# Start-up of the first feed-forward block: token and first weight-unit loads in halves, with matching changes to the split, transpose and matmul order on ACT, DVE and PE

A Trainium2 kernel in raw Bass, reviewed for correctness before it was run.

## The reference

~~~python
import jax, jax.numpy as jnp
from jax import lax
import numpy as np
D_MODEL = 1024
BATCH = 1
SEQ = 256
DEPTH = 2
N_META = 16
D_MIX = D_MODEL
POOL_WIDTH = D_MIX // 4
POOL_WINDOWS = (2, 4, 8, 16)
POOL_GROUP = POOL_WIDTH // len(POOL_WINDOWS)
CONV_WIDTH = D_MIX // 4
CONV_K = 3
GLA_WIDTH = D_MIX // 2
GLA_HEADS = 4
GLA_DV = GLA_WIDTH // GLA_HEADS
GLA_DK = GLA_DV // 2
GLA_KW = GLA_HEADS * GLA_DK
GLA_GATE_RANK = 16
GLA_TAU = 16.0
GLA_CHUNK = 64
D_FF = 2816
FFN_RESID = 0.5
EPS = 1e-6
PROJ_SIZES = (POOL_WIDTH, CONV_WIDTH, CONV_WIDTH, CONV_WIDTH, GLA_KW, GLA_KW, GLA_WIDTH, GLA_GATE_RANK, GLA_WIDTH)
D_PROJ = sum(PROJ_SIZES)
kernel_name = 'hymba_pool_conv_gla_macaron_block'
def rms_norm(x, g):
    xf = x.astype(jnp.float32)
    y = xf * lax.rsqrt(jnp.mean(xf * xf, axis=-1, keepdims=True) + EPS)
    return (y * g.astype(jnp.float32)).astype(x.dtype)
def swiglu(h, w_gate, w_up, w_down):
    return (jax.nn.silu(h @ w_gate) * (h @ w_up)) @ w_down
def pool_mixer(p, w_group, scale):
    B, L, _ = p.shape
    pg = p.reshape(B, L, len(POOL_WINDOWS), POOL_GROUP).astype(jnp.float32)
    csum = jnp.cumsum(pg, axis=1)
    pos = jnp.arange(1, L + 1, dtype=jnp.float32)
    outs = []
    for i, w in enumerate(POOL_WINDOWS):
        ci = csum[:, :, i]
        prev = jnp.pad(ci, ((0, 0), (w, 0), (0, 0)))[:, :L]
        cnt = jnp.minimum(pos, float(w))[None, :, None]
        outs.append((ci - prev) / cnt - pg[:, :, i])
    m = jnp.stack(outs, axis=2).astype(p.dtype)
    y = jnp.einsum('blgc,gcd->blgd', m, w_group)
    return y.reshape(B, L, POOL_WIDTH) * scale
def conv_mixer(gate_b, gate_c, u, w_conv):
    z = gate_c * u
    y = lax.conv_general_dilated(
        z, w_conv[:, None, :].astype(z.dtype), window_strides=(1,),
        padding=[(CONV_K - 1, 0)], dimension_numbers=('NWC', 'WIO', 'NWC'),
        feature_group_count=CONV_WIDTH)
    return gate_b * y
def gla_mixer(q, k, v, g_low, out_gate, w_g2, b_g2, norm_g):
    B, L, _ = q.shape
    out_dtype = q.dtype
    f32 = jnp.float32
    log_a = jax.nn.log_sigmoid((g_low @ w_g2 + b_g2).astype(f32)) / GLA_TAU
    pad_front = (-N_META) % GLA_CHUNK
    Lp = L + pad_front
    n_chunks = Lp // GLA_CHUNK
    def to_chunks(t, d):
        t = jnp.pad(t.astype(f32), ((0, 0), (pad_front, 0), (0, 0)))
        t = t.reshape(B, n_chunks, GLA_CHUNK, GLA_HEADS, d)
        return t.transpose(1, 0, 3, 2, 4)
    qc = to_chunks(q, GLA_DK) * (GLA_DK ** -0.5)
    kc = to_chunks(k, GLA_DK)
    vc = to_chunks(v, GLA_DV)
    gc = to_chunks(log_a, GLA_DK)
    causal = jnp.tril(jnp.ones((GLA_CHUNK, GLA_CHUNK), dtype=bool))
    def step(S, inp):
        qi, ki, vi, gi = inp
        b = jnp.cumsum(gi, axis=2)
        inter = jnp.einsum('bhtd,bhde->bhte', qi * jnp.exp(b), S)
        diff = b[:, :, :, None, :] - b[:, :, None, :, :]
        decay = jnp.exp(jnp.where(causal[:, :, None], diff, -jnp.inf))
        scores = jnp.einsum('bhtd,bhsd,bhtsd->bhts', qi, ki, decay)
        intra = jnp.einsum('bhts,bhse->bhte', scores, vi)
        b_last = b[:, :, -1:, :]
        S = S * jnp.exp(b_last[:, :, 0, :])[..., None] + jnp.einsum(
            'bhsd,bhse->bhde', ki * jnp.exp(b_last - b), vi)
        return S, inter + intra
    S0 = jnp.zeros((B, GLA_HEADS, GLA_DK, GLA_DV), f32)
    _, o = lax.scan(step, S0, (qc, kc, vc, gc))
    o = o.transpose(1, 0, 3, 2, 4).reshape(B, Lp, GLA_HEADS, GLA_DV)[:, pad_front:]
    o = o * lax.rsqrt(jnp.mean(o * o, axis=-1, keepdims=True) + EPS)
    o = o * norm_g.reshape(GLA_HEADS, GLA_DV).astype(f32)
    o = o.reshape(B, L, GLA_WIDTH) * jax.nn.silu(out_gate.astype(f32))
    return o.astype(out_dtype)
def setup_inputs(seed: int = 0) -> dict:
    key = jax.random.key(seed)
    ks = jax.random.split(key, 22)
    f32 = jnp.float32
    nrm = lambda k, shape, s: jax.random.normal(k, shape, f32) * s
    gain = lambda k, shape: 1.0 + 0.02 * jax.random.normal(k, shape, f32)
    return {
        'x': nrm(ks[0], (BATCH, SEQ, D_MODEL), 1.0),
        'meta': nrm(ks[1], (N_META, D_MODEL), 1.0),
        'ffn1_pre': gain(ks[2], (DEPTH, D_MODEL)),
        'ffn1_post': gain(ks[3], (DEPTH, D_MODEL)),
        'ffn1_wg': nrm(ks[4], (DEPTH, D_MODEL, D_FF), D_MODEL ** -0.5),
        'ffn1_wu': nrm(ks[5], (DEPTH, D_MODEL, D_FF), D_MODEL ** -0.5),
        'ffn1_wd': nrm(ks[6], (DEPTH, D_FF, D_MODEL), D_FF ** -0.5),
        'mix_pre': gain(ks[7], (DEPTH, D_MODEL)),
        'mix_post': gain(ks[8], (DEPTH, D_MODEL)),
        'w_in': nrm(ks[9], (DEPTH, D_MODEL, D_PROJ), D_MODEL ** -0.5),
        'pool_w': nrm(ks[10], (DEPTH, len(POOL_WINDOWS), POOL_GROUP, POOL_GROUP), POOL_GROUP ** -0.5),
        'pool_scale': gain(ks[11], (DEPTH, POOL_WIDTH)),
        'conv_w': nrm(ks[12], (DEPTH, CONV_K, CONV_WIDTH), CONV_K ** -0.5),
        'gla_w2': nrm(ks[13], (DEPTH, GLA_GATE_RANK, GLA_KW), GLA_GATE_RANK ** -0.5),
        'gla_b2': nrm(ks[14], (DEPTH, GLA_KW), 0.01),
        'gla_norm': gain(ks[15], (DEPTH, GLA_WIDTH)),
        'w_out': nrm(ks[16], (DEPTH, D_MIX, D_MODEL), D_MIX ** -0.5),
        'ffn2_pre': gain(ks[17], (DEPTH, D_MODEL)),
        'ffn2_post': gain(ks[18], (DEPTH, D_MODEL)),
        'ffn2_wg': nrm(ks[19], (DEPTH, D_MODEL, D_FF), D_MODEL ** -0.5),
        'ffn2_wu': nrm(ks[20], (DEPTH, D_MODEL, D_FF), D_MODEL ** -0.5),
        'ffn2_wd': nrm(ks[21], (DEPTH, D_FF, D_MODEL), D_FF ** -0.5),
    }
def reference(x, meta, ffn1_pre, ffn1_post, ffn1_wg, ffn1_wu, ffn1_wd,
              mix_pre, mix_post, w_in, pool_w, pool_scale, conv_w,
              gla_w2, gla_b2, gla_norm, w_out,
              ffn2_pre, ffn2_post, ffn2_wg, ffn2_wu, ffn2_wd):
    B = x.shape[0]
    h = jnp.concatenate(
        [jnp.broadcast_to(meta.astype(x.dtype)[None], (B, N_META, D_MODEL)), x], axis=1)
    split_idx = np.cumsum(PROJ_SIZES)[:-1].tolist()
    for l in range(DEPTH):
        f = swiglu(rms_norm(h, ffn1_pre[l]), ffn1_wg[l], ffn1_wu[l], ffn1_wd[l])
        h = h + FFN_RESID * rms_norm(f, ffn1_post[l])
        a = rms_norm(h, mix_pre[l])
        proj = a @ w_in[l]
        p_pool, c_b, c_c, c_u, g_q, g_k, g_v, g_low, g_out = jnp.split(proj, split_idx, axis=-1)
        y_pool = pool_mixer(p_pool, pool_w[l], pool_scale[l])
        y_conv = conv_mixer(c_b, c_c, c_u, conv_w[l])
        y_gla = gla_mixer(g_q, g_k, g_v, g_low, g_out, gla_w2[l], gla_b2[l], gla_norm[l])
        mix = jnp.concatenate([y_pool, y_conv, y_gla], axis=-1) @ w_out[l]
        h = h + rms_norm(mix, mix_post[l])
        f = swiglu(rms_norm(h, ffn2_pre[l]), ffn2_wg[l], ffn2_wu[l], ffn2_wd[l])
        h = h + FFN_RESID * rms_norm(f, ffn2_post[l])
    return h[:, N_META:]
_drawn_inputs = setup_inputs
def setup_inputs(seed=0):
    import zlib
    import numpy as np
    out = dict(_drawn_inputs(seed))
    spreads = {}
    factors = {'ffn1_post': 3.232,
     'mix_post': 2.691,
     'pool_scale': 12.181,
     'gla_b2': 8.0,
     'gla_norm': 13.593,
     'ffn2_pre': 4.072,
     'ffn2_post': 16.417}
    for name, (base, spread) in spreads.items():
        noise = np.random.default_rng([zlib.crc32(name.encode()), seed]).standard_normal(out[name].shape)
        drawn = base * np.exp(spread * noise) if base else spread * noise
        out[name] = __import__('jax').numpy.asarray(drawn.astype(out[name].dtype))
    for name, factor in factors.items():
        out[name] = (out[name] * factor).astype(out[name].dtype)
    return out
~~~

## The kernel before

This version passed the check below.

Parts that the change does not touch are left out, as marked.

~~~python
from contextlib import ExitStack
import numpy as np
import concourse.bass as bass
from concourse import mybir
ALU = mybir.AluOpType
ACT = mybir.ActivationFunctionType
F32 = mybir.dt.float32
F32R = mybir.dt.float32r
I32 = mybir.dt.int32
U32 = mybir.dt.uint32
P = 128
NMETA = 16
D = 1024
KT = D // P
FF = 2816
FT = FF // P
GROUPS = FT // 2
HEADS = 4
EPS = 1e-6
RING = 4
UNIT = 2048
DOWN_K = (6, 6, 5, 5)
MAGIC = 1595932649.0
NEWTON = ((1.6819105, 0.70394764), (1.5000005, 0.50000016))
LOG_DECAY_MIN = -50.0
MIX_UNITS = 15
LATE = 4
WARM_START, WARM_BOUNDARY = 11, 6
C_QK = 1024
PROJ = (("glow", 2048, 128), ("v0", 1536, 256), ("pool", 0, 256), ("v1", 1792, 256), ("cb", 256, 256),
        ("cc", 512, 256), ("cu", 768, 256), ("g0", 2064, 256), ("g1", 2320, 256))
OUT = {name: n + 1 for n, name in enumerate(("glow", "qk", "v0", "pool", "v1", "cb", "cc", "cu", "g0", "g1"))}
EVACS = len(OUT)
JOB_BANK = (4, 4, 0, 0, 0, 4, 0, 4)
POOL_WINDOWS = (2, 4, 8, 16)
BASE = 4
LEVELS = (8, 16)
MASKED = 1 + len(LEVELS)
JOBS = MASKED + 5
# ... lines 40 to 53 left out
def trunk(nc, x, meta, ffn1_pre, ffn1_post, ffn1_wg, ffn1_wu, ffn1_wd, mix_pre, mix_post, w_in,
          pool_w, pool_scale, conv_w, gla_w2, gla_b2, gla_norm, w_out,
          ffn2_pre, ffn2_post, ffn2_wg, ffn2_wu, ffn2_wd, consts, out):
    SEQ = x.shape[1]
    T = SEQ + NMETA
    DEPTH = w_in.shape[0]
    TAIL = T - 2 * P
    FFN_UNITS = 2 * GROUPS + 4 * len(DOWN_K)
# ... lines 62 to 73 left out
    NB = len(phases)
    def weights(ph):
        wg, wu, wd = (ffn1_wg, ffn1_wu, ffn1_wd) if ph["kind"] == "ffn1" else (ffn2_wg, ffn2_wu, ffn2_wd)
        tiled = lambda w: w[ph["layer"]].rearrange("(k p) n -> p k n", p=P)
        return tiled(wg), tiled(wu), tiled(wd)
    ctx = ExitStack()
    with ctx:
        def sb(name, shape, dt=F32):
            return ctx.enter_context(nc.sbuf_tensor(name, shape, dt))
        def sem(name):
            return ctx.enter_context(nc.semaphore(name))
# ... lines 85 to 111 left out
        PAD = 16
# ... lines 113 to 128 left out
        laid[0] = 0
        x_tok = place("x_tok", [P, 2, D])
        meta_tok = place("meta_tok", [NMETA, D])
        par_rows = place("par_rows", [P, P])
        out_tok = place("out_tok", [P, 2, D])
# ... lines 134 to 153 left out
        y_tmp = sq_new
        inv_dec = lt
        c_b = lt
        y_head = v
        f_flat = f[:, :, :].rearrange("p k t -> p (k t)")
        n_win = 2 * (PAD + T)
        pool_in, win_a, win_b = (f_flat[:, i * n_win:(i + 1) * n_win].rearrange("p (a t) -> p a t", a=2)
                                 for i in range(3))
        ps = ctx.enter_context(nc.psum_tensor("ps", [P, 8, 512], F32))
        raw_in = [sem(f"raw_in{i}") for i in range(RING)]
        unit_hi = sem("unit_hi")
        unit_lo = sem("unit_lo")
        unit_used = sem("unit_used")
        ident_in = sem("ident_in")
        gain_in = sem("gain_in")
        par_in = sem("par_in")
        masks_in = sem("masks_in")
        mix_in = sem("mix_in")
        x_in = sem("x_in")
        zeroed = sem("zeroed")
        ones_set = sem("ones_set")
        ends_tr = sem("ends_tr")
        staged = [sem(f"staged{i}") for i in range(4)]
        par_ready = sem("par_ready")
        h_ready = sem("h_ready")
        xh_ready = sem("xh_ready")
        xl_ready = sem("xl_ready")
        sq_ready = sem("sq_ready")
        pre_sum = sem("pre_sum")
        ss_pre = sem("ss_pre")
        pre_root = sem("pre_root")
        post_root = sem("post_root")
        eps_set = sem("eps_set")
        r_out = sem("r_out")
        late_scaled = sem("late_scaled")
        dve = sem("dve")
        gate_ready = sem("gate_ready")
# ... lines 191 to 228 left out
        C = {}
# ... lines 230 to 238 left out
        def col(name, layer, i):
            base, per = C[name]
            c = base + layer * per + i
            return par[:, c:c + 1]
        def load_rows(eng, name, src, per, landed):
            r0 = C[name][0]
            if name == "conv_w":
                by_tile = src.rearrange("l j (a p) -> (l j a) p", p=P)
            else:
                by_tile = src.rearrange("l (a p) -> (l a) p", p=P)
            eng.dma_start(par_rows[r0:r0 + DEPTH * per, :], by_tile).then_inc(landed, 16)
        def f32(ap):
            return ap.bitcast(F32)
        def sum_bank(ph):
            return 5 if ph["kind"] == "mix" else 4
        def last_of(ph, what):
            return ph["u0"] + what + 1 + RING
        UP_UNITS = 2 * GROUPS
        MIX_SIZE = [UNIT] * 2 + [1024] + [UNIT] * 12
        @block.sync
        def _(sp):
            def load(slot, value, *copies):
                sp.wait_ge(unit_lo, value)
                for dst, src in copies:
                    sp.dma_start(dst, src).then_inc(raw_in[slot], 16)
            def first_loads():
                sp.dma_start(meta_tok[:, :], meta).then_inc(x_in, 16)
                for tt in range(2):
                    sp.dma_start(x_tok[:, tt], x[0, tt * P:(tt + 1) * P, :]).then_inc(x_in, 16)
                for name, src, per in rows[1:]:
                    load_rows(sp, name, src, per, par_in)
            def constant_loads():
                sp.dma_start(cst[:, P:], consts[:, P:]).then_inc(masks_in, 16)
                sp.dma_start(w2[:, :, :], gla_w2.rearrange("l r n -> r l n")).then_inc(mix_in, 16)
                sp.wait_ge(zeroed, 1)
                for g in range(2):
                    sp.dma_start(wp[g * 64:g * 64 + 64, :, :, g * 64:g * 64 + 64].rearrange("c l a d -> c (l a) d"),
                                 pool_w.rearrange("l (a g) c d -> g c (l a) d", g=2)[g]).then_inc(mix_in, 16)
            for ph in phases:
                u0, layer = ph["u0"], ph["layer"]
                if ph["kind"] != "mix":
                    wg, wu, wd = weights(ph)
                    def up_unit(j, value, cols):
                        slot = (u0 + j) % RING
                        dst = raw[:, slot].rearrange("p (s k n) -> p s k n", s=2, k=4)
                        ks = slice(4 * (j % 2), 4 * (j % 2) + 4)
                        load(slot, value, (dst[:, 0], wg[:, ks, cols]), (dst[:, 1], wu[:, ks, cols]))
                    for j in range(2):
                        up_unit(j, u0 + j + 1, slice(0, 256))
                        if j == 0 and u0 == 0:
                            first_loads()
                        if j == 1 and u0 == 0:
                            constant_loads()
                    with sp.Fori(0, GROUPS // 2) as i:
                        for j in range(4):
                            up_unit(2 + j, i * 4 + (u0 + 2 + j + 1), bass.ds(i * 512 + 256 + 256 * (j // 2), 256))
                    with sp.Fori(0, KT // 2) as i:
                        k0 = 0
                        for j, nk in enumerate(DOWN_K):
                            slot = (u0 + UP_UNITS + j) % RING
                            dst = raw[:, slot, 0:nk * 256].rearrange("p (k n) -> p k n", k=nk)
                            cols = bass.ds(i * 256, 256)
                            load(slot, i * 4 + (u0 + UP_UNITS + j + 1),
                                 (dst[:, 0:3], wd[:, k0:k0 + 3, cols]), (dst[:, 3:nk], wd[:, k0 + 3:k0 + nk, cols]))
                            k0 += nk
                else:
                    wi = w_in[layer].rearrange("(k p) n -> p k n", p=P)
                    wo = w_out[layer].rearrange("(k p) n -> p k n", p=P)
                    def block_unit(j, w, k0, nk, c0, n):
                        slot = (u0 + j) % RING
                        dst = raw[:, slot, 0:nk * n].rearrange("p (k n) -> p k n", k=nk)
                        half = nk // 2
                        load(slot, u0 + j + 1, (dst[:, 0:half], w[:, k0:k0 + half, c0:c0 + n]),
                             (dst[:, half:nk], w[:, k0 + half:k0 + nk, c0:c0 + n]))
                    block_unit(0, wi, 0, 4, C_QK, 512)
                    block_unit(1, wi, 4, 4, C_QK, 512)
                    for j, (_, c0, n) in enumerate(PROJ):
                        block_unit(2 + j, wi, 0, 8, c0, n)
                    for j in range(4):
                        block_unit(11 + j, wo, 4 * (j % 2), 4, 512 * (j // 2), 512)
            for n, (half, tt) in enumerate(((0, 0), (0, 1), (1, 0), (1, 1))):
                cols = slice(half * 512, half * 512 + 512)
                sp.wait_ge(staged[n], 1)
                sp.dma_start(out[0, tt * P:(tt + 1) * P, cols], out_tok[:, tt, cols]).then_inc(done_out, 16)
            sp.wait_ge(done_out, 64)
        @block.scalar
        def _(act):
            dummies = iter(range(tables.shape[1]))
            def load_table(function):
                n = next(dummies)
                act.activation(tables[:, n:n + 1], ones[:, 0:1], function)
            act.dma_start(cst[:, 0:P], consts[:, 0:P]).then_inc(ident_in, 16)
            load_rows(act, *rows[0], gain_in)
            act.wait_ge(ones_set, 1)
            load_table(ACT.Copy)
            def high(slot, n, arrived, free):
                act.wait_ge(raw_in[slot], arrived)
                act.wait_ge(unit_used, free)
                act.activation(w_hi[:, slot, 0:n], raw[:, slot, 0:n], ACT.Copy).then_inc(unit_hi, 1)
            def high_unit(u, n):
                high(u % RING, n, 32 * (u // RING + 1), u + 1)
            def split_h(bnd, gain, layer, t0):
                for kk in range(KT):
                    act.wait_ge(h_ready, 8 * bnd + kk + 1)
                    act.activation(x_hi[:, kk, t0:T], h[:, kk, t0:T], ACT.Copy,
                                   scale=col(gain, layer, kk)).then_inc(xh_ready, 1)
                    act.activation(f[:, kk, t0:T], h[:, kk, t0:T], ACT.Square).then_inc(sq_ready, 1)
            def pair_evac(blk, pair, bank, t0, sem_, count):
                src = ps[:, bank:bank + 2, 0:T - t0]
                if pair < 3:
                    act.wait_ge(sem_, count)
                    if pair == 2:
                        act.wait_ge(sq_sum, 3 * blk + 1)
                    dst = sq_acc if pair == 0 else sq_new
                    act.activation(dst[:, :, t0:T], src, ACT.Square).then_inc(sq_pair, 1)
                else:
                    act.wait_ge(sq_sum, 3 * blk + 2)
                    act.wait_ge(tile_done, blk + 1)
                    act.activation(sq_new[:, 0, t0:T], src[:, 0], ACT.Square).then_inc(sq_pair, 1)
                    act.wait_ge(sem_, count)
                    act.activation(sq_new[:, 1, t0:T], src[:, 1], ACT.Square).then_inc(sq_pair, 1)
                act.activation(f[:, 2 * pair:2 * pair + 2, t0:T], src, ACT.Copy).then_inc(pair_out, 1)
            def high_x(kk):
                act.wait_ge(h_ready, kk + 1)
                act.activation(x_hi[:, kk, :], h[:, kk, :], ACT.Copy, scale=col("ffn1_pre", 0, kk)).then_inc(xh_ready, 1)
            high_unit(0, UNIT)
            act.wait_ge(par_ready, 1)
            for kk in range(KT):
                high_x(kk)
            high_unit(1, UNIT)
            for kk in range(KT):
                act.activation(f[:, kk, :], h[:, kk, :], ACT.Square).then_inc(sq_ready, 1)
            act.wait_ge(eps_set, 1)
            load_table(ACT.Sqrt)
            for ph in phases:
                u0, layer, bnd, t0 = ph["u0"], ph["layer"], ph["b"], ph["t_in"]
                if bnd:
                    split_h(bnd, {"ffn1": "ffn1_pre", "mix": "mix_pre", "ffn2": "ffn2_pre"}[ph["kind"]], layer, t0)
                for u in range(3 if bnd else 2, RING):
                    high_unit(u0 + u, UNIT)
                def pre_rms():
                    act.wait_ge(ss_pre, bnd + 1)
                    act.activation(ms[:, t0:T], ps[:, sum_bank(ph), 0:T - t0], ACT.Sqrt, bias=eps[:, :],
                                   scale=1.0 / D).then_inc(pre_root, 1)
                if ph["kind"] != "mix":
                    fi = ph["f"]
                    def group(parity, ua, i4, i32, idx, dst, first=False):
                        if first and bnd == 0:
                            pre_rms()
                        high(ua % RING, UNIT, i32 + 32 * (ua // RING + 1), i4 + (ua + 1))
                        if first and bnd:
                            pre_rms()
                        if first:
                            load_table(ACT.Silu)
                        act.wait_ge(gate_ready, idx)
                        act.activation(gate[:, parity, :, t0:T], gate[:, parity, :, t0:T], ACT.Silu)\
                           .then_inc(silu_done, 1)
                        high((ua + 1) % RING, UNIT, i32 + 32 * ((ua + 1) // RING + 1), i4 + (ua + 2))
                        act.wait_ge(hid_mul, idx)
                        act.activation(dst, up[:, parity, :, t0:T], ACT.Copy).then_inc(hid_hi_ready, 1)
                    group(0, u0 + RING, 0, 0, GROUPS * fi + 1, hid_hi[:, 0:2, t0:T], first=True)
                    with act.Fori(0, GROUPS // 2) as i:
# ... lines 401 to 404 left out
                    for pair in range(KT // 2):
# ... lines 406 to 408 left out
                        for j in range(4):
                            u = d0 + 4 * pair + j + RING
                            if not last_pair:
                                high_unit(u, DOWN_K[j] * 256)
                            elif j < 3 and bnd < NB - 1:
                                high_unit(u, UNIT)
                        pair_evac(bnd, pair, 4 + 2 * (pair % 2), t0, unit_used, last_of(ph, UP_UNITS + 4 * pair + 3))
                else:
                    m, t1 = ph["m"], ph["t_out"]
                    def ahead(j):
                        high_unit(u0 + j + RING, MIX_SIZE[j + RING] if j + RING < MIX_UNITS else UNIT)
                    def decays(j):
                        act.wait_ge(dec_arg, JOBS * m + j + 1)
# ... lines 422 to 463 left out
                    act.activation(v_tok[:, 0:2, :], ps[:, 4:6, :], ACT.Copy)
                    act.activation(v_tok[0:TAIL, 2, :], ps[0:TAIL, 6, :], ACT.Copy).then_inc(act_out, 1)
                    decays(2)
                    ahead(6)
# ... lines 468 to 486 left out
                    load_table(ACT.Silu)
                    act.wait_ge(unit_used, last_of(ph, 10))
                    def high_y(n, kk, src):
                        act.wait_ge(y_ready, 8 * m + n)
                        act.activation(x_hi[:, kk, :], src, ACT.Copy).then_inc(y_hi, 1)
                    for kk in range(4):
                        high_y(4, kk, (y_tmp if kk < 2 else c_cu)[:, kk % 2, :])
# ... lines 494 to 515 left out
        def _(v_):
# ... lines 517 to 521 left out
            def low(slot, n, count):
                v_.wait_ge(unit_hi, count)
                v_.tensor_tensor(w_lo[:, slot, 0:n], raw[:, slot, 0:n], f32(w_hi[:, slot, 0:n]), ALU.subtract)\
                  .then_inc(unit_lo, 1)
            def low_unit(u, n):
                low(u % RING, n, u + 1)
            def rsqrt(src, n, mean, tmp, dst):
                c = mark(v_.tensor_scalar(mean, src, 1.0 / n, EPS, ALU.mult, ALU.add))
                v_.wait_ge(dve, c)
                c = mark(v_.tensor_scalar(dst.bitcast(I32), mean.bitcast(I32), -0.5, MAGIC, ALU.mult, ALU.add))
                for plus, minus in NEWTON:
                    v_.wait_ge(dve, c)
                    c = mark(v_.tensor_tensor(tmp, dst, dst, ALU.mult))
                    v_.wait_ge(dve, c)
                    c = mark(v_.scalar_tensor_tensor(tmp, tmp, -minus, mean, ALU.mult, ALU.mult))
                    v_.wait_ge(dve, c)
                    c = mark(v_.scalar_tensor_tensor(dst, tmp, plus, dst, ALU.add, ALU.mult))
                v_.wait_ge(dve, c)
            def tok(r, a, t0):
                return r[:, t0:T].unsqueeze(1).to_broadcast([P, a, T - t0])
            def new_h(bnd, post, pre, layer, layer_pre, t0, final):
                def low_x(kk):
                    v_.wait_ge(xh_ready, 8 * bnd + kk + 1)
                    v_.scalar_tensor_tensor(x_lo[:, kk, t0:T], h[:, kk, t0:T], col(pre, layer_pre, kk),
                                            f32(x_hi[:, kk, t0:T]), ALU.mult, ALU.subtract).then_inc(xl_ready, 1)
                c = {}
                def scale(kk, n):
# ... lines 549 to 551 left out
                def add(kk):
                    if final and kk >= LATE:
                        v_.wait_ge(late_scaled, (kk - LATE) // 2 + 1)
                    else:
                        v_.wait_ge(dve, c[kk])
                    v_.scalar_tensor_tensor(h[:, kk, t0:T], f[:, kk, t0:T], col(post, layer, kk),
                                            h[:, kk, t0:T], ALU.mult, ALU.add).then_inc(h_ready, 1)
                for kk in range(KT):
                    if kk < 2:
                        scale(kk, 1)
                    elif kk % 2 == 0 and not (final and kk >= LATE):
                        scale(kk, 2)
                    if kk > 1 and not final:
                        low_x(kk - 2)
                    add(kk)
                if not final:
                    low_x(KT - 2)
                    low_x(KT - 1)
            def other_parameters():
                v_.wait_ge(ends_tr, 1 + KT + 1)
                c = mark(v_.tensor_copy(par[:, n_first:n_rows], ps[:, 6, T + n_first:T + n_rows]))
                v_.wait_ge(dve, c)
                for name in ("ffn1_post", "ffn2_post"):
                    cs = slice(C[name][0], C[name][0] + DEPTH * KT)
                    last = v_.tensor_scalar(par[:, cs], par[:, cs], 0.5, None, ALU.mult)
                c = mark(last)
                v_.wait_ge(dve, c)
                v_.sem_inc(par_ready, 1)
            v_.memset(ones[:, :], 1.0).then_inc(ones_set, 1)
            v_.memset(eps[:, :], EPS).then_inc(eps_set, 1)
            for _ in range(RING):
                v_.sem_inc(unit_lo, 1)
            v_.sem_inc(up_evac, 1)
            v_.sem_inc(up_evac, 1)
            low_unit(0, UNIT)
            v_.wait_ge(ends_tr, 1)
            v_.tensor_copy(par[:, 0:n_first], ps[:, 7, T:T + n_first]).then_inc(par_ready, 1)
            def low_x(kk):
                v_.wait_ge(xh_ready, kk + 1)
                v_.scalar_tensor_tensor(x_lo[:, kk, :], h[:, kk, :], col("ffn1_pre", 0, kk),
                                        f32(x_hi[:, kk, :]), ALU.mult, ALU.subtract).then_inc(xl_ready, 1)
            for kk in range(KT):
                v_.wait_ge(ends_tr, kk + 2)
                v_.tensor_copy(h[:, kk, :], ps[:, kk, 0:T]).then_inc(h_ready, 1)
            for kk in range(KT - 1):
                low_x(kk)
            low_unit(1, UNIT)
            low_x(KT - 1)
            POST = {"ffn1": "ffn1_post", "mix": "mix_post", "ffn2": "ffn2_post"}
            PRE = {"ffn1": "ffn1_pre", "mix": "mix_pre", "ffn2": "ffn2_pre"}
            for ph in phases:
                u0, layer, bnd, t0 = ph["u0"], ph["layer"], ph["b"], ph["t_in"]
                low_unit(u0 + (3 if bnd else 2), UNIT)
                def pre_rms():
                    v_.wait_ge(pre_root, bnd + 1)
                    c = mark(v_.reciprocal(r_pre[:, t0:T], ms[:, t0:T]))
                    v_.wait_ge(dve, c)
                def sum_squares(pair, ts):
                    v_.wait_ge(sq_pair, 5 * bnd + pair + 1)
                    v_.tensor_tensor(sq_acc[:, :, ts:T], sq_acc[:, :, ts:T], sq_new[:, :, ts:T], ALU.add)\
                      .then_inc(sq_sum, 1)
                    if pair == 2:
                        v_.wait_ge(sq_sum, 3 * bnd + 2)
                        v_.tensor_tensor(sq_acc[:, 0, ts:T], sq_acc[:, 0, ts:T], sq_acc[:, 1, ts:T], ALU.add)\
                          .then_inc(sq_sum, 1)
                if ph["kind"] != "mix":
                    fi = ph["f"]
                    def group(parity, ua, i4, idx, first=False):
                        if first and bnd == 0:
                            other_parameters()
                            pre_rms()
                            low_unit(3, UNIT)
                        low(ua % RING, UNIT, i4 + (ua + 1))
                        if first and bnd:
                            pre_rms()
                        v_.wait_ge(unit_used, i4 + (ua + 2))
                        v_.wait_ge(hid_lo_ready, idx)
                        bank = 4 * parity
                        v_.tensor_tensor(gate[:, parity, :, t0:T], ps[:, bank:bank + 2, 0:T - t0],
                                         tok(r_pre, 2, t0), ALU.mult).then_inc(gate_ready, 1)
                        v_.tensor_tensor(up[:, parity, :, t0:T], ps[:, bank + 2:bank + 4, 0:T - t0],
                                         tok(r_pre, 2, t0), ALU.mult).then_inc(up_evac, 1)
                        low((ua + 1) % RING, UNIT, i4 + (ua + 2))
                    group(0, u0 + RING, 0, GROUPS * fi + 1, first=True)
                    with v_.Fori(0, GROUPS // 2) as i:
# ... lines 637 to 639 left out
                    for pair in range(KT // 2):
                        last_pair = pair == KT // 2 - 1
                        for j in range(4):
                            u = d0 + 4 * pair + j + RING
                            if not last_pair:
                                low_unit(u, DOWN_K[j] * 256)
                            elif j < 3 and bnd < NB - 1:
                                low_unit(u, UNIT)
                        if pair in (1, 2):
                            sum_squares(pair, t0)
                    t_end = t0
                else:
                    m, t_end = ph["m"], ph["t_out"]
                    def ahead(j):
                        low_unit(u0 + j + RING, MIX_SIZE[j + RING] if j + RING < MIX_UNITS else UNIT)
                    def by_block(x_, bs, n):
                        return x_[:, :, 0:n].rearrange("p a (n s) -> p a n s", s=bs)
                    def exponents(j):
# ... lines 658 to 676 left out
                        else:
# ... lines 678 to 680 left out
                            v_.tensor_tensor(d[:, :, 2 * P:T], b[:, :, 2 * P:T], ref.to_broadcast([P, 2, TAIL]),
                                             ALU.subtract).then_inc(dec_arg, 1)
                    def keys_of(j):
                        if j == 0:
# ... lines 685 to 710 left out
                    def low_y(n, kk, src):
                        v_.wait_ge(y_hi, 8 * m + n)
                        v_.tensor_tensor(x_lo[:, kk, :], src, f32(x_hi[:, kk, :]), ALU.subtract).then_inc(y_lo, 1)
                    def out_of_psum(name, dst, bank, n_tiles=2, used=None):
                        if used is not None:
                            v_.wait_ge(unit_used, last_of(ph, used))
                        ins = v_.tensor_tensor(dst, ps[:, bank:bank + n_tiles, 0:T], tok(r_pre, n_tiles, 0), ALU.mult)
                        ins.then_inc(m_evac, 1)
                    ahead(0)
                    ahead(1)
                    pre_rms()
                    v_.wait_ge(unit_used, last_of(ph, 2))
                    v_.tensor_tensor(glow, ps[0:NMETA, 4, 0:T], r_pre[0:NMETA, :], ALU.mult).then_inc(m_evac, 1)
                    v_.wait_ge(m_cleared, m + 1)
# ... lines 725 to 841 left out
        def _(pool):
# ... lines 843 to 846 left out
            for ph in phases:
                bnd, t0 = ph["b"], ph["t_in"]
                one = pre_acc[:, 0:1]
                for n, (dst, a0, a1, tiles) in enumerate((
                        (pre_acc, f[:, 0:2], f[:, 2:4], 4), (pre_acc, pre_acc, f[:, 4:6], 6),
                        (one, one, pre_acc[:, 1:2], 6), (one, one, f[:, 6:7], 7), (one, one, f[:, 7:8], 8))):
                    pool.wait_ge(sq_ready, 8 * bnd + tiles)
                    if n:
                        pool.wait_ge(pre_sum, 5 * bnd + n)
                    pool.tensor_tensor(dst[:, :, t0:T], a0[:, :, t0:T], a1[:, :, t0:T], ALU.add).then_inc(pre_sum, 1)
                if ph["kind"] != "mix":
                    fi = ph["f"]
# ... lines 859 to 931 left out
        def _(pe):
            def mm3(out_, wh, wl, xh, xl, first, last):
                pe.matmul(out_, wh, xh, start=first, stop=False)
                pe.matmul(out_, wh, xl, start=False, stop=False)
                return pe.matmul(out_, wl, xh, start=False, stop=last)
            def unit(slot, count, view, k_list, m_list, bank, xs, t0, k_first, k_last, high=None, low=None,
                     m_sets=None, after=None, before_last=None, at=-1):
                pe.wait_ge(unit_lo, count)
                xh, xl = xs
                m_sets = m_sets or [m_list]
                def low_part(kk, kg, ms_):
                    pe.wait_ge(*low(kg))
                    for mm in ms_:
                        last = pe.matmul(ps[:, bank + mm, 0:T - t0], view(w_hi, kk, mm), xl[:, kg, t0:T],
                                         start=False, stop=kg == k_last)
                    return last
                for n, ms_ in enumerate(m_sets):
                    for kk, kg in enumerate(k_list):
                        if before_last and n == len(m_sets) - 1 and kk == at % len(k_list):
                            before_last()
                        outs = [ps[:, bank + mm, 0:T - t0] for mm in ms_]
                        if high:
                            pe.wait_ge(*high(kg))
                        for o, mm in zip(outs, ms_):
                            if not high:
                                last = mm3(o, view(w_hi, kk, mm), view(w_lo, kk, mm), xh[:, kg, t0:T], xl[:, kg, t0:T],
                                           kg == k_first, kg == k_last)
                            else:
                                pe.matmul(o, view(w_hi, kk, mm), xh[:, kg, t0:T], start=kg == k_first, stop=False)
                                pe.matmul(o, view(w_lo, kk, mm), xh[:, kg, t0:T], start=False, stop=False)
                        if high and kk:
                            low_part(kk - 1, kg - 1, ms_)
                    if high:
                        last = low_part(kk, kg, ms_)
                    if after and n < len(m_sets) - 1 and after[n] is not None:
                        last.then_inc(after[n], 1)
                last.then_inc(unit_used, 1)
            def up_view(slot):
                def view(w, kk, mm):
                    tiles = w[:, slot].rearrange("p (s k n) -> p s k n", s=2, k=4)
                    return tiles[:, mm // 2, kk, (mm % 2) * P:(mm % 2 + 1) * P]
                return view
            def k_view(slot, nk, n):
                def view(w, kk, mm):
                    return w[:, slot, 0:nk * n].rearrange("p (k n) -> p k n", k=nk)[:, kk, mm * P:(mm + 1) * P]
                return view
            def sum_h(ph, t0):
                pe.wait_ge(pre_sum, 5 * ph["b"] + 5)
# ... lines 980 to 983 left out
                    pe.wait_ge(sq_sum, 3 * blk + 3)
                else:
                    pe.wait_ge(sq_pair, 5 * blk + 3 + part)
                src = sq_new[:, part - 1, t0:T] if part else sq_acc[:, 0, t0:T]
                ins = pe.matmul(ps[:, 3, 0:T - t0], ones[:, 0:P], src, start=part == 0, stop=part == 2)
                if part == 2:
                    ins.then_inc(ss_post, 1)
            def stay_warm(bank, products):
                for _ in range(products):
                    pe.matmul(ps[:, bank, 0:T], ones[:, 0:P], ones[:, :], start=True, stop=True)
            for _ in range(RING):
                pe.sem_inc(unit_used, 1)
            pe.wait_ge(ones_set, 1)
            stay_warm(0, WARM_START)
            pe.wait_ge(ident_in, 16)
            pe.wait_ge(gain_in, 16)
            pe.transpose(ps[:, 7, T:T + n_first], par_rows[0:n_first, :], ident[0:n_first, 0:n_first])\
              .then_inc(ends_tr, 1)
            pe.wait_ge(x_in, 48)
            for kk in range(KT):
                if kk == KT - 1:
                    pe.wait_ge(par_ready, 1)
                pe.transpose(ps[:, kk, 0:NMETA], meta_tok[:, kk * P:(kk + 1) * P], ident[0:NMETA, 0:NMETA])
                for tt in range(2):
                    last = pe.transpose(ps[:, kk, NMETA + tt * P:NMETA + (tt + 1) * P],
                                        x_tok[:, tt, kk * P:(kk + 1) * P], ident)
                last.then_inc(ends_tr, 1)
            pe.wait_ge(h_ready, 4)
            for ph in phases:
                u0, layer, bnd, t0 = ph["u0"], ph["layer"], ph["b"], ph["t_in"]
                xs = (x_hi, x_lo)
                x_waits = dict(high=lambda kg: (xh_ready, 8 * bnd + kg + 1), low=lambda kg: (xl_ready, 8 * bnd + kg + 1))
                if ph["kind"] != "mix":
                    fi = ph["f"]
                    def group(parity, ja, i4, idx, before_last=None, **waits):
                        pe.wait_ge(up_evac, idx)
                        for j in range(2):
                            u = u0 + ja + j
                            unit(u % RING, i4 + (u + 1 + RING), up_view(u % RING), range(4 * j, 4 * j + 4), range(4),
                                 4 * parity, xs, t0, 0, KT - 1, before_last=before_last if j else None, **waits)
                    def before_last():
                        if bnd == 0:
                            pe.wait_ge(par_in, 16 * (len(rows) - 1))
                            pe.wait_ge(h_ready, KT)
                            pe.transpose(ps[:, 6, T:T + n_rows], par_rows[0:n_rows, :], ident[0:n_rows, 0:n_rows])\
                              .then_inc(ends_tr, 1)
                        sum_h(ph, t0)
                    group(0, 0, 0, GROUPS * fi + 1, before_last=before_last, **x_waits)
                    pe.wait_ge(pre_root, bnd + 1)
                    if bnd == 0:
                        pe.wait_ge(par_ready, 2)
                    with pe.Fori(0, GROUPS // 2) as i:
                        for g in (1, 2):
                            group(g % 2, 2 * g, i * 4, i * 2 + (GROUPS * fi + g + 1))
                    d0 = u0 + UP_UNITS
                    hid = (hid_hi, hid_lo)
                    pe.wait_ge(up_evac, GROUPS * fi + GROUPS + 1)
                    def hid_tile(kg):
                        return (hid_lo_ready, GROUPS * fi + kg // 2 + 1 + 2)
                    for pair in range(KT // 2):
# ... lines 1044 to 1046 left out
                        for j, nk in enumerate(DOWN_K):
                            u = d0 + 4 * pair + j
                            kw = {}
                            if pair == 0:
                                kw = dict(high=hid_tile, low=hid_tile)
                            if pair == 3 and j == 3:
                                sum_f(bnd, t0, 0)
                                kw = dict(m_sets=[[0], [1]], after=[tile_done], before_last=lambda: sum_f(bnd, t0, 1))
                            unit(u % RING, u + 1 + RING, k_view(u % RING, nk, 256), range(k0, k0 + nk), range(2),
                                 4 + 2 * (pair % 2), hid, t0, 0, FT - 1, **kw)
                            k0 += nk
                    sum_f(bnd, t0, 2)
                else:
# ... lines 1060 to 1176 left out
                    wait_out("g1")
                    y_waits = dict(high=lambda kg: (y_hi, 8 * m + kg + 1), low=lambda kg: (y_lo, 8 * m + kg + 1))
                    out_unit(11, 0, **y_waits)
                    out_unit(12, 0, **y_waits)
# ... lines 1181 to 1186 left out
            for half in range(2):
                for tt in range(2):
                    for kk in range(4 * half, 4 * half + 4):
                        pe.wait_ge(h_ready, 8 * NB + kk + 1)
                        last = pe.transpose(ps[:, 2 * tt + half, (kk % 4) * P:(kk % 4 + 1) * P],
                                            h[:, kk, NMETA + tt * P:NMETA + (tt + 1) * P], ident)
                    last.then_inc(ends_tr, 1)
_INS = ["x", "meta", "ffn1_pre", "ffn1_post", "ffn1_wg", "ffn1_wu", "ffn1_wd", "mix_pre", "mix_post", "w_in",
        "pool_w", "pool_scale", "conv_w", "gla_w2", "gla_b2", "gla_norm", "w_out",
        "ffn2_pre", "ffn2_post", "ffn2_wg", "ffn2_wu", "ffn2_wd"]
def kernel(**inputs):
# ... lines 1198 to 1202 left out
    args = [nc.dram_tensor(n, a.shape, mybir.dt.from_np(a.dtype), kind="ExternalInput").ap()
            for n, a in arrays.items()]
    out = nc.dram_tensor("out", inputs["x"].shape, F32, kind="ExternalOutput").ap()
# ... lines 1206 to 1209 left out
~~~

## The change

The change shortens the time before the first useful matmuls. The token rows arrive in column halves from two issuing queues, and weight unit 0 arrives in two halves of two k-tiles each, with its own semaphores for the first half. ACT and DVE split each weight half into high and low parts between the token tiles. PE transposes only the first four token tiles, starts unit 0 on the first two k-tiles, transposes the other four tiles into banks 4 to 7, and then finishes the unit.

~~~diff
--- before.py
+++ after.py
@@ -168,9 +168,12 @@
         gain_in = sem("gain_in")
         par_in = sem("par_in")
         masks_in = sem("masks_in")
         mix_in = sem("mix_in")
-        x_in = sem("x_in")
+        x_in = [sem(f"x_in{i}") for i in range(2)]
+        first_in = sem("first_in")
+        first_hi = sem("first_hi")
+        first_lo = sem("first_lo")
         zeroed = sem("zeroed")
         ones_set = sem("ones_set")
         ends_tr = sem("ends_tr")
         staged = [sem(f"staged{i}") for i in range(4)]
@@ -260,15 +263,21 @@
             def load(slot, value, *copies):
                 sp.wait_ge(unit_lo, value)
                 for dst, src in copies:
                     sp.dma_start(dst, src).then_inc(raw_in[slot], 16)
-            def first_loads():
-                sp.dma_start(meta_tok[:, :], meta).then_inc(x_in, 16)
-                for tt in range(2):
-                    sp.dma_start(x_tok[:, tt], x[0, tt * P:(tt + 1) * P, :]).then_inc(x_in, 16)
+            def first_unit():
+                wg, wu, _ = weights(phases[0])
+                dst = raw[:, 0].rearrange("p (s k n) -> p s k n", s=2, k=4)
+                sp.dma_start(meta_tok[:, :], meta).then_inc(x_in[0], 16)
+                for half in range(2):
+                    cols, ks = slice(half * 512, half * 512 + 512), slice(2 * half, 2 * half + 2)
+                    landed = raw_in[0] if half else first_in
+                    sp.dma_start(x_tok[:, 0, cols], x[0, 0:P, cols]).then_inc(x_in[half], 16)
+                    sp.dma_start(dst[:, 0, ks], wg[:, ks, 0:256]).then_inc(landed, 16)
+                    sp.dma_start(dst[:, 1, ks], wu[:, ks, 0:256]).then_inc(landed, 16)
+            def constant_loads():
                 for name, src, per in rows[1:]:
                     load_rows(sp, name, src, per, par_in)
-            def constant_loads():
                 sp.dma_start(cst[:, P:], consts[:, P:]).then_inc(masks_in, 16)
                 sp.dma_start(w2[:, :, :], gla_w2.rearrange("l r n -> r l n")).then_inc(mix_in, 16)
                 sp.wait_ge(zeroed, 1)
                 for g in range(2):
@@ -283,11 +292,12 @@
                         dst = raw[:, slot].rearrange("p (s k n) -> p s k n", s=2, k=4)
                         ks = slice(4 * (j % 2), 4 * (j % 2) + 4)
                         load(slot, value, (dst[:, 0], wg[:, ks, cols]), (dst[:, 1], wu[:, ks, cols]))
                     for j in range(2):
-                        up_unit(j, u0 + j + 1, slice(0, 256))
                         if j == 0 and u0 == 0:
-                            first_loads()
+                            first_unit()
+                        else:
+                            up_unit(j, u0 + j + 1, slice(0, 256))
                         if j == 1 and u0 == 0:
                             constant_loads()
                     with sp.Fori(0, GROUPS // 2) as i:
                         for j in range(4):
@@ -328,8 +338,11 @@
                 n = next(dummies)
                 act.activation(tables[:, n:n + 1], ones[:, 0:1], function)
             act.dma_start(cst[:, 0:P], consts[:, 0:P]).then_inc(ident_in, 16)
             load_rows(act, *rows[0], gain_in)
+            for half in range(2):
+                cols = slice(half * 512, half * 512 + 512)
+                act.dma_start(x_tok[:, 1, cols], x[0, P:2 * P, cols]).then_inc(x_in[half], 16)
             act.wait_ge(ones_set, 1)
             load_table(ACT.Copy)
             def high(slot, n, arrived, free):
                 act.wait_ge(raw_in[slot], arrived)
@@ -360,11 +373,23 @@
                 act.activation(f[:, 2 * pair:2 * pair + 2, t0:T], src, ACT.Copy).then_inc(pair_out, 1)
             def high_x(kk):
                 act.wait_ge(h_ready, kk + 1)
                 act.activation(x_hi[:, kk, :], h[:, kk, :], ACT.Copy, scale=col("ffn1_pre", 0, kk)).then_inc(xh_ready, 1)
-            high_unit(0, UNIT)
+            def first_high(half):
+                tiles = lambda w: w[:, 0].rearrange("p (s k n) -> p s k n", s=2, k=4)[:, :, 2 * half:2 * half + 2]
+                if half:
+                    act.wait_ge(raw_in[0], 32)
+                else:
+                    act.wait_ge(first_in, 32)
+                act.activation(tiles(w_hi), tiles(raw), ACT.Copy).then_inc(unit_hi if half else first_hi, 1)
             act.wait_ge(par_ready, 1)
-            for kk in range(KT):
+            for kk in range(2):
+                high_x(kk)
+            first_high(0)
+            for kk in range(2, 4):
+                high_x(kk)
+            first_high(1)
+            for kk in range(4, KT):
                 high_x(kk)
             high_unit(1, UNIT)
             for kk in range(KT):
                 act.activation(f[:, kk, :], h[:, kk, :], ACT.Square).then_inc(sq_ready, 1)
@@ -582,21 +607,36 @@
             for _ in range(RING):
                 v_.sem_inc(unit_lo, 1)
             v_.sem_inc(up_evac, 1)
             v_.sem_inc(up_evac, 1)
-            low_unit(0, UNIT)
+            def first_low(half):
+                tiles = lambda w: w[:, 0].rearrange("p (s n) -> p s n", s=2)[:, :, 512 * half:512 * half + 512]
+                if half:
+                    v_.wait_ge(unit_hi, 1)
+                else:
+                    v_.wait_ge(first_hi, 1)
+                v_.tensor_tensor(tiles(w_lo), tiles(raw), f32(tiles(w_hi)), ALU.subtract)\
+                  .then_inc(unit_lo if half else first_lo, 1)
             v_.wait_ge(ends_tr, 1)
             v_.tensor_copy(par[:, 0:n_first], ps[:, 7, T:T + n_first]).then_inc(par_ready, 1)
             def low_x(kk):
                 v_.wait_ge(xh_ready, kk + 1)
                 v_.scalar_tensor_tensor(x_lo[:, kk, :], h[:, kk, :], col("ffn1_pre", 0, kk),
                                         f32(x_hi[:, kk, :]), ALU.mult, ALU.subtract).then_inc(xl_ready, 1)
-            for kk in range(KT):
+            def copy_h(kk):
                 v_.wait_ge(ends_tr, kk + 2)
                 v_.tensor_copy(h[:, kk, :], ps[:, kk, 0:T]).then_inc(h_ready, 1)
-            for kk in range(KT - 1):
-                low_x(kk)
+            for kk in range(4):
+                copy_h(kk)
+            first_low(0)
+            low_x(0)
+            low_x(1)
+            first_low(1)
+            for kk in range(4, KT):
+                copy_h(kk)
+                low_x(kk - 2)
             low_unit(1, UNIT)
+            low_x(KT - 2)
             low_x(KT - 1)
             POST = {"ffn1": "ffn1_post", "mix": "mix_post", "ffn2": "ffn2_post"}
             PRE = {"ffn1": "ffn1_pre", "mix": "mix_pre", "ffn2": "ffn2_pre"}
             for ph in phases:
@@ -998,18 +1038,42 @@
             pe.wait_ge(ident_in, 16)
             pe.wait_ge(gain_in, 16)
             pe.transpose(ps[:, 7, T:T + n_first], par_rows[0:n_first, :], ident[0:n_first, 0:n_first])\
               .then_inc(ends_tr, 1)
-            pe.wait_ge(x_in, 48)
-            for kk in range(KT):
+            def transpose_x(kk):
                 if kk == KT - 1:
                     pe.wait_ge(par_ready, 1)
                 pe.transpose(ps[:, kk, 0:NMETA], meta_tok[:, kk * P:(kk + 1) * P], ident[0:NMETA, 0:NMETA])
                 for tt in range(2):
                     last = pe.transpose(ps[:, kk, NMETA + tt * P:NMETA + (tt + 1) * P],
                                         x_tok[:, tt, kk * P:(kk + 1) * P], ident)
                 last.then_inc(ends_tr, 1)
-            pe.wait_ge(h_ready, 4)
+            pe.wait_ge(x_in[0], 48)
+            for kk in range(4):
+                transpose_x(kk)
+            def first_unit():
+                view = up_view(0)
+                pe.wait_ge(h_ready, 4)
+                for half in range(2):
+                    if half:
+                        pe.wait_ge(unit_lo, 1 + RING)
+                    else:
+                        pe.wait_ge(first_lo, 1)
+                    for kk in range(2 * half, 2 * half + 2):
+                        pe.wait_ge(xh_ready, kk + 1)
+                        for mm in range(4):
+                            pe.matmul(ps[:, mm, 0:T], view(w_hi, kk, mm), x_hi[:, kk, :], start=kk == 0, stop=False)
+                            pe.matmul(ps[:, mm, 0:T], view(w_lo, kk, mm), x_hi[:, kk, :], start=False, stop=False)
+                    if half == 0:
+                        pe.wait_ge(x_in[1], 32)
+                        for kk in range(4, KT):
+                            transpose_x(kk)
+                    for kk in range(2 * half, 2 * half + 2):
+                        pe.wait_ge(xl_ready, kk + 1)
+                        for mm in range(4):
+                            last = pe.matmul(ps[:, mm, 0:T], view(w_hi, kk, mm), x_lo[:, kk, :], start=False,
+                                             stop=False)
+                last.then_inc(unit_used, 1)
             for ph in phases:
                 u0, layer, bnd, t0 = ph["u0"], ph["layer"], ph["b"], ph["t_in"]
                 xs = (x_hi, x_lo)
                 x_waits = dict(high=lambda kg: (xh_ready, 8 * bnd + kg + 1), low=lambda kg: (xl_ready, 8 * bnd + kg + 1))
@@ -1018,8 +1082,11 @@
                     def group(parity, ja, i4, idx, before_last=None, **waits):
                         pe.wait_ge(up_evac, idx)
                         for j in range(2):
                             u = u0 + ja + j
+                            if u == 0 and not j and waits:
+                                first_unit()
+                                continue
                             unit(u % RING, i4 + (u + 1 + RING), up_view(u % RING), range(4 * j, 4 * j + 4), range(4),
                                  4 * parity, xs, t0, 0, KT - 1, before_last=before_last if j else None, **waits)
                     def before_last():
                         if bnd == 0:
~~~

## The check

The check is the build for the chip, then a run in the instruction-level simulator with its race detector on. The run must end, and the outputs must be finite and agree with the reference within bounds. The ways it can end:

A. it passes
B. a data race: two accesses to the same memory (SBUF, PSUM or DRAM) that nothing orders, a PSUM bank conflict among them
C. a semaphore race: a wait that different increments can meet, or an increment or clear that is not ordered with a wait and can change what the wait sees
D. deadlock or hang: instructions wait on each other for ever, whether the build finds the cycle, the simulator stops, or the run times out
E. NaN or inf turns up in an output or on the way
F. wrong values: finite, but they differ from the reference by more than the check allows
G. a read of memory that was never written or still holds another tile's data, or an access out of bounds
H. the build refuses the kernel: no space, an operand or instruction that the hardware rules do not allow, or a check of the builder such as low-precision accumulation
I. the chip stops the program with an error

## The review, before the run

**Load counts.** `x_in[0]` gets 16 from `meta_tok`, 16 from SP's half 0 and 16 from ACT's half 0, so 48. `x_in[1]` gets 16 + 16 = 32. PE waits for exactly these totals, so two queues sharing a semaphore cannot satisfy a wait early. Tiles 0–3 read columns 0–511 and tiles 4–7 read 512–1023, which matches the halves.

Half 0 of the weights puts 32 on `first_in`; half 1 puts 32 on `raw_in[0]`. Unit 4 then expects 64 on `raw_in[0]`, which is 32 + 32. SP loads unit 4 only at `unit_lo` >= 5, after `first_low(1)`. `first_low(0)` precedes that on the same in-order engine; the old code already relies on a later increment covering an earlier instruction (`v_tok`, `other_parameters`).

**Ring counters.** `unit_hi` rises once for unit 0 (`first_high(1)`), `unit_lo` once (`first_low(1)`, reaching 5) and `unit_used` once (end of `first_unit`, reaching 5). Later waits keep their meaning: `low_unit(1)` needs `unit_hi` 2, PE's unit 1 needs `unit_lo` 6, and DVE's first evacuation needs `unit_used` 6. The dropped `unit_used` and `unit_lo` waits for unit 0 were met by initial increments and guarded nothing.

**Deadlock trace.**
- PE: tiles 0–3, `h_ready` 4, `first_lo` 1, `xh_ready` 1–2, `x_in[1]`, tiles 4–7, `xl_ready` 1–2, `unit_lo` 5, `xh_ready` 3–4, `xl_ready` 3–4.
- ACT: `high_x` 0–1, `first_high(0)`, `high_x` 2–3, `first_high(1)`, `high_x` 4–7, unit 1.
- DVE: `copy_h` 0–3, `first_low(0)`, `low_x` 0–1, `first_low(1)`, then `copy_h(kk)` with `low_x(kk - 2)`, unit 1, `low_x` 6–7.

The tightest link is `low_x(2)`, which sits behind `copy_h(4)` and `ends_tr` 6. PE issues transposes 4–7 before waiting for any `xl_ready`, so this closes. `first_low(1)` needs `high_x(3)`, hence `h_ready` 4, which is already given. No cycle.

**PSUM.** Unit 0 writes banks 0–3 after `pe.wait_ge(h_ready, 4)`, when DVE has emptied them. The late transposes touch banks 4–7 only, so they do not clear the open groups; the Trainium skill's PSUM page limits the clear to the output's own bank. Tile 7 still waits for `par_ready` before touching bank 7. Bank 4 is reused by `sum_h` and bank 6 by the parameter transpose only after `h_ready` 8. `start=kk == 0` is set once per bank, before everything else; unit 1 begins at `kg` 4 and carries the stop at `kg` 7.

**Weight halves.** ACT's view selects k-tiles `2h:2h+2` for each s. DVE's view selects columns `512h:512h+512` of each s. With 256 columns per tile these are the same bytes. PE reads half 0 after `first_lo`, which follows `first_hi` and `first_in`; half 1 follows `unit_lo`. Slot 0 of `w_hi` is rewritten only after `unit_used` 5. The patterns have at most three free dimensions.

**Same-engine hazards.** `low_x(kk)` reads `h` written by DVE, but `xh_ready` passes through ACT's `h_ready` wait. `par` is ordered by `par_ready` in the same way.

**Branch in `group`.** `u == 0 and not j and waits` holds only in phase 0's first group; looped groups have `ja` >= 2. `first_unit` uses the whole T, consistent with the full-width `x_hi` and `x_lo` written there.

**Numerics.** The same three products are accumulated; only the order differs.

**Least trust.** `x_tok` comes from a placed region whose overlays are not shown, and its second half is now read while `x_lo` is being written. `x_lo` serves both block kinds, so it is unlikely to share that region. Intermediates such as `gate` and `f` are written only after transposes 4–7, through `unit_used` 6 or `h_ready` 8.

Chances: A 89%, B 4%, C 2%, D 2%, E 0.5%, F 1%, G 0.5%, H 1%, I 0%.

Forecast: A.

## The result

The version passed the check. It also gave the right result on a Trainium2 chip.

## An earlier try

An earlier version of this change failed with a data race:

~~~text
RaceCondition: Single-core race (core 0)
WRITE(raw) without proper synchronization with prior op READ(raw) which is DVE instruction #8, but this WRITE is only synchronized with DVE instructions through #7. The current op is SDMA packets on HWDGE queue of SP (qSPDynamicHW) engines 0,1,2,3,4,5,6,7,8,9,10,11,12,13,14,15 (#26 on engine 0).
Prior Instruction I-1691 : DVE TensorTensor wait:S[first_hi]>=1 out=[dt.float32r@w_lo_set:[[8192, 128], [1024, 2], [1, 512]]] in=[dt.float32@raw_set:[[8192, 128], [1024, 2], [1, 512]], dt.float32@w_hi_set:[[8192, 128], [1024, 2], [1, 512]]] op=AluOpType.subtract  update:S[first_lo]++1
Current Instruction I-136 :  SP DMACopy out=[dt.float32@raw_set:[[8192, 128], [256, 4], [1, 256]], R64[SP_bcreg0_lo:SP_bcreg0_hi]] in=[dt.float32@in_ffn1_wg_set:R[SP_tmp_134][[2816, 128], [360448, 4], [1, 256]], R64[SP_bcreg0_lo:SP_bcreg0_hi]] queue=qSPDynamicHW mode=Copy oob_is_err=True cce_op=AluOpType.bypass single_packet=False ant_dge_precooked=True  update:S[raw_in0]+=16
~~~

From that version to this one:

~~~diff
--- before.py
+++ after.py
@@ -374,27 +374,26 @@
             def high_x(kk):
                 act.wait_ge(h_ready, kk + 1)
                 act.activation(x_hi[:, kk, :], h[:, kk, :], ACT.Copy, scale=col("ffn1_pre", 0, kk)).then_inc(xh_ready, 1)
             def first_high(half):
                 tiles = lambda w: w[:, 0].rearrange("p (s k n) -> p s k n", s=2, k=4)[:, :, 2 * half:2 * half + 2]
                 if half:
                     act.wait_ge(raw_in[0], 32)
                 else:
                     act.wait_ge(first_in, 32)
-                act.activation(tiles(w_hi), tiles(raw), ACT.Copy).then_inc(first_hi, 1)
+                act.activation(tiles(w_hi), tiles(raw), ACT.Copy).then_inc(unit_hi if half else first_hi, 1)
             act.wait_ge(par_ready, 1)
             for kk in range(2):
                 high_x(kk)
             first_high(0)
             for kk in range(2, 4):
                 high_x(kk)
             first_high(1)
-            act.sem_inc(unit_hi, 1)
             for kk in range(4, KT):
                 high_x(kk)
             high_unit(1, UNIT)
             for kk in range(KT):
                 act.activation(f[:, kk, :], h[:, kk, :], ACT.Square).then_inc(sq_ready, 1)
             act.wait_ge(eps_set, 1)
             load_table(ACT.Sqrt)
             for ph in phases:
                 u0, layer, bnd, t0 = ph["u0"], ph["layer"], ph["b"], ph["t_in"]
@@ -605,36 +604,39 @@
                 v_.sem_inc(par_ready, 1)
             v_.memset(ones[:, :], 1.0).then_inc(ones_set, 1)
             v_.memset(eps[:, :], EPS).then_inc(eps_set, 1)
             for _ in range(RING):
                 v_.sem_inc(unit_lo, 1)
             v_.sem_inc(up_evac, 1)
             v_.sem_inc(up_evac, 1)
             def first_low(half):
                 tiles = lambda w: w[:, 0].rearrange("p (s n) -> p s n", s=2)[:, :, 512 * half:512 * half + 512]
-                v_.wait_ge(first_hi, half + 1)
-                v_.tensor_tensor(tiles(w_lo), tiles(raw), f32(tiles(w_hi)), ALU.subtract).then_inc(first_lo, 1)
+                if half:
+                    v_.wait_ge(unit_hi, 1)
+                else:
+                    v_.wait_ge(first_hi, 1)
+                v_.tensor_tensor(tiles(w_lo), tiles(raw), f32(tiles(w_hi)), ALU.subtract)\
+                  .then_inc(unit_lo if half else first_lo, 1)
             v_.wait_ge(ends_tr, 1)
             v_.tensor_copy(par[:, 0:n_first], ps[:, 7, T:T + n_first]).then_inc(par_ready, 1)
             def low_x(kk):
                 v_.wait_ge(xh_ready, kk + 1)
                 v_.scalar_tensor_tensor(x_lo[:, kk, :], h[:, kk, :], col("ffn1_pre", 0, kk),
                                         f32(x_hi[:, kk, :]), ALU.mult, ALU.subtract).then_inc(xl_ready, 1)
             def copy_h(kk):
                 v_.wait_ge(ends_tr, kk + 2)
                 v_.tensor_copy(h[:, kk, :], ps[:, kk, 0:T]).then_inc(h_ready, 1)
             for kk in range(4):
                 copy_h(kk)
             first_low(0)
             low_x(0)
             low_x(1)
             first_low(1)
-            v_.sem_inc(unit_lo, 1)
             for kk in range(4, KT):
                 copy_h(kk)
                 low_x(kk - 2)
             low_unit(1, UNIT)
             low_x(KT - 2)
             low_x(KT - 1)
             POST = {"ffn1": "ffn1_post", "mix": "mix_post", "ffn2": "ffn2_post"}
             PRE = {"ffn1": "ffn1_pre", "mix": "mix_pre", "ffn2": "ffn2_pre"}
             for ph in phases:
@@ -1046,19 +1048,22 @@
                                         x_tok[:, tt, kk * P:(kk + 1) * P], ident)
                 last.then_inc(ends_tr, 1)
             pe.wait_ge(x_in[0], 48)
             for kk in range(4):
                 transpose_x(kk)
             def first_unit():
                 view = up_view(0)
                 pe.wait_ge(h_ready, 4)
                 for half in range(2):
-                    pe.wait_ge(first_lo, half + 1)
+                    if half:
+                        pe.wait_ge(unit_lo, 1 + RING)
+                    else:
+                        pe.wait_ge(first_lo, 1)
                     for kk in range(2 * half, 2 * half + 2):
                         pe.wait_ge(xh_ready, kk + 1)
                         for mm in range(4):
                             pe.matmul(ps[:, mm, 0:T], view(w_hi, kk, mm), x_hi[:, kk, :], start=kk == 0, stop=False)
                             pe.matmul(ps[:, mm, 0:T], view(w_lo, kk, mm), x_hi[:, kk, :], start=False, stop=False)
                     if half == 0:
                         pe.wait_ge(x_in[1], 32)
                         for kk in range(4, KT):
                             transpose_x(kk)
~~~

## Which parts matter

Each of these was run through the same check:

- the change without its part at lines 1011 to 1022 (from `pe.wait_ge(h_ready, 4)`) of the kernel before: deadlocked ("DeadlockException: Deadlock detected! / simulate(): machine quiescent with 28 timeline(s) still parked — deadlock: /   core 0 I-1682: parked on SemWait { wait: SyncWait { sync_type: semaphore, id: 119, ant_name: Some("ends_tr"), wait_mode: sem_ge_imm, wait_value: Some(2), wait_reg: None }, receive_overhead_ns: 7 }")

## Why

**Reuse of raw slot 0.** The earlier try decides this place. It kept `first_lo` on both halves of `first_low` and then raised `unit_lo` with a bare `v_.sem_inc(unit_lo, 1)`.

SP's loop loads unit 4 into slot 0. In the first trip, with `j` = 2 and `u0` = 0, `up_unit(2 + j, i * 4 + (u0 + 2 + j + 1), ...)` waits for `unit_lo` >= 5. Four initial increments plus the bare one gave exactly 5.

The detector reported that SP's write was "only synchronized with DVE instructions through #7", while the read of `raw` was DVE instruction #8. Counting from 1 and leaving out the bare increments, the printed DVE instructions are two memsets, the copy into `par`, `copy_h(0)` to `copy_h(3)` (#4 to #7), then `first_low(0)` as #8. A path that carries #7 is visible: ACT's `high_x(3)` waits for `h_ready` 4, and the next `first_high(1)` released DVE. Nothing carried the end of #8.

The Trainium skill's "PSUM — Partial Sum Buffer" says that an increment on a sequencer-only instruction can fire while earlier engine work is in flight, and that the increment belongs on the producing instruction. The version here does that with `.then_inc(unit_lo if half else first_lo, 1)`. The completion of `first_low(1)` brings `unit_lo` to 5. `first_low(0)` is earlier on the same engine, and the detector accepted that order for both reads. ACT's two reads of `raw` are covered because each `first_low` waits for the matching `first_hi` or `unit_hi`. The contrast with `other_parameters` is useful: there `v_.wait_ge(dve, c)` stands before the bare `v_.sem_inc(par_ready, 1)`.

The fix also moved the `unit_hi` increment onto `first_high(1)` and changed the second-half waits of DVE and PE. Those parts were not run separately.

**PE order.** DVE runs `copy_h(4)`, then `low_x(2)`. `copy_h(4)` waits for `ends_tr` 6, which the transpose of tile 4 supplies. PE issues tiles 4 to 7 inside `if half == 0:`, before the second half waits for `xl_ready` 3. Moving those transposes behind the second half would make PE wait for DVE's `low_x(2)`, while the earlier `copy_h(4)` on DVE waits for PE; that slip was not run.

The run with the PE part left out shows a coarser failure. `transpose_x` is then defined but never called. PE raises `ends_tr` to 1 with the gain transpose and next stops at `pe.wait_ge(h_ready, 4)`. DVE's `copy_h(0)` is the first of the instructions that raise `h_ready`, and it waits for `ends_tr` 2, the value in the report. The next PE transposes lie after PE's wait. This confirms that the pieces belong together; it does not test the placement of tiles 4 to 7.

**Load counts.** `x_in[0]` totals 48 and `x_in[1]` 32, and PE waits for the full totals. `first_in` and `raw_in[0]` each get 32 from unit 0, so unit 4 still meets 64 on `raw_in[0]`. Had all four copies of unit 0 gone to `raw_in[0]`, ACT's later wait for 64 on it would have been met before unit 4 landed; not run.

**PSUM.** The open groups are in banks 0 to 3 and the late transposes write banks 4 to 7. `start=kk == 0` opens each bank once, and unit 1 continues to `kg` 7. Tile 7 still waits for `par_ready`. No run varies this.

**Not settled.** The `place` call for `x_tok` is printed, but the lines that show what else shares its region are left out. The pass shows no conflict there, but not which line ensures it.

## On a chip

A race-detector pass does not give the start-up time that the new order is meant to save, and no timing is shown. This version also gave the right result on a Trainium2 chip, which covers the behaviour of that run. For the earlier try no chip run is shown; by the Trainium skill's "PSUM — Partial Sum Buffer" its bare increment was no completion signal, so whether the data came out wrong would depend on timing.

## The review in hindsight

The forecast was right. The deciding step was the sentence that SP loads unit 4 only at `unit_lo` >= 5, after `first_low(1)`, with `first_low(0)` earlier on the same in-order engine. That is exactly where the earlier try raced.

The reasoning there was thinner than the place deserved. It did not say that the increment rides on `first_low(1)` itself through `.then_inc(unit_lo if half else first_lo, 1)`, which is the difference that bears on the reported race; the paragraph on ring counters names `first_low(1)` as what raises `unit_lo`, but not why that matters. A reader could apply the same sentence to a bare `v_.sem_inc(unit_lo, 1)` after `first_low(1)` and pass it wrongly.

The place named for least trust, the placed region of `x_tok`, was left at "unlikely" because its overlays are not shown. Nothing in the runs points there; the evidence points to the reuse of `raw` slot 0. The trace of transposes 4 to 7 ahead of `xl_ready` was correct.

## What to carry to other kernels

When one unit of a ring is split into parts with semaphores of their own, check which instruction raises the ring's old semaphore, since the load that refills the slot may, as here, still wait on that one. Check that the increment rides on the last engine instruction that reads the slot or on a later engine instruction of the same engine, or follows a wait for its completion or an explicit drain of that engine, and that every other read of the slot, on any engine, is ordered before it; a bare semaphore increment after that instruction raced here. When producers are moved into the middle of a consumer's sequence, place each wait and each increment in code order on every engine and confirm that no producer stands behind a wait that needs it.
